# Per-token inverse root in the shared RMS-norm helper `rsqrt_steps`, moved from GpSimd to ScalarE

A Trainium2 kernel in Tile, reviewed for correctness before it was run.

## The reference

~~~python
import jax
import jax.numpy as jnp
from jax import lax
import numpy as np
D_MODEL = 1024
BATCH = 1
SEQ = 512
DEPTH = 1
PLE_DIM = 256
D_FF = 2816
N_HEADS = 8
N_KV_HEADS = 2
HEAD_DIM = 64
HEADS_PER_GROUP = N_HEADS // N_KV_HEADS
NSA_WIDTH = N_HEADS * HEAD_DIM
KV_WIDTH = N_KV_HEADS * HEAD_DIM
S5_WIDTH = D_MODEL - NSA_WIDTH
S5_GROUP = 16
S5_GROUPS = S5_WIDTH // S5_GROUP
S5_STATE = 64
CMP_LEN = 32
CMP_STRIDE = 16
CMP_HIDDEN = 256
SEL_BLOCK = 64
SEL_TOPK = 16
WINDOW = 512
Q_BLOCK = 128
ROPE_THETA = 10000.0
RMS_EPS = 1e-6
NEG = -1e30
BIG = 1e9
IN_COLS = NSA_WIDTH + 6 * KV_WIDTH + 3 * N_HEADS + S5_WIDTH
kernel_name = "hybrid_nsa_s5_macaron_block"
def rmsnorm(x, g):
    xf = x.astype(jnp.float32)
    y = xf * lax.rsqrt(jnp.mean(xf * xf, axis=-1, keepdims=True) + RMS_EPS)
    return (y * g.astype(jnp.float32)).astype(x.dtype)
def swiglu(x, w1, w3, w2):
    return (jax.nn.silu(x @ w1) * (x @ w3)) @ w2
def rope(x, pos):
    half = HEAD_DIM // 2
    inv = ROPE_THETA ** (-jnp.arange(half, dtype=jnp.float32) / half)
    ang = pos[:, None] * inv[None, :]
    cos = jnp.cos(ang)[None, :, None, :]
    sin = jnp.sin(ang)[None, :, None, :]
    xf = x.astype(jnp.float32)
    x1, x2 = xf[..., :half], xf[..., half:]
    return jnp.concatenate([x1 * cos - x2 * sin, x1 * sin + x2 * cos], axis=-1).astype(x.dtype)
def masked_softmax(s, mask):
    s = jnp.where(mask, s, NEG)
    m = jnp.max(s, axis=-1, keepdims=True)
    e = jnp.where(mask, jnp.exp(s - m), 0.0)
    return e / jnp.maximum(jnp.sum(e, axis=-1, keepdims=True), 1e-30)
def compress(kv, pe, w1, w2):
    B, L = kv.shape[:2]
    n_cmp = (L - CMP_LEN) // CMP_STRIDE + 1
    tok = jnp.arange(n_cmp)[:, None] * CMP_STRIDE + jnp.arange(CMP_LEN)[None, :]
    blk = kv[:, tok] + pe[None, None, :, None, :]
    blk = jnp.transpose(blk, (0, 1, 3, 2, 4)).reshape(B, n_cmp, N_KV_HEADS, CMP_LEN * HEAD_DIM)
    return jax.nn.gelu(blk @ w1) @ w2
def nsa_attention(q, k_cmp, v_cmp, k_slc, v_slc, k_win, v_win, gates, pe_k, pe_v, wk1, wk2, wv1, wv2):
    B, L = q.shape[:2]
    G, HPG, DK = N_KV_HEADS, HEADS_PER_GROUP, HEAD_DIM
    n_cmp = (L - CMP_LEN) // CMP_STRIDE + 1
    n_sel = L // SEL_BLOCK
    n_qb = L // Q_BLOCK
    top_k = min(SEL_TOPK, n_sel)
    scale = DK ** -0.5
    kc = compress(k_cmp, pe_k, wk1, wk2)
    vc = compress(v_cmp, pe_v, wv1, wv2)
    c_start = jnp.arange(n_cmp) * CMP_STRIDE
    c_end = c_start + CMP_LEN - 1
    s_start = jnp.arange(n_sel) * SEL_BLOCK
    overlap = ((c_start[:, None] < s_start[None, :] + SEL_BLOCK)
               & (c_start[:, None] + CMP_LEN > s_start[None, :])).astype(jnp.float32)
    ks_blk = jnp.transpose(k_slc.reshape(B, n_sel, SEL_BLOCK, G, DK), (0, 3, 1, 2, 4))
    vs_blk = jnp.transpose(v_slc.reshape(B, n_sel, SEL_BLOCK, G, DK), (0, 3, 1, 2, 4))
    kw_pad = jnp.pad(k_win, ((0, 0), (WINDOW, 0), (0, 0), (0, 0)))
    vw_pad = jnp.pad(v_win, ((0, 0), (WINDOW, 0), (0, 0), (0, 0)))
    b_ix = jnp.arange(B)[:, None, None, None]
    g_ix = jnp.arange(G)[None, :, None, None]
    blk_ids = jnp.arange(n_sel)
    q_blocks = jnp.transpose(q.reshape(B, n_qb, Q_BLOCK, G, HPG, DK), (1, 0, 2, 3, 4, 5))
    g_blocks = jnp.transpose(gates.reshape(B, n_qb, Q_BLOCK, G, HPG, 3), (1, 0, 2, 3, 4, 5))
    def one_block(args):
        c, qc, gc = args
        t = c * Q_BLOCK + jnp.arange(Q_BLOCK)
        s = jnp.einsum('bqghd,bcgd->bghqc', qc, kc).astype(jnp.float32) * scale
        p_cmp = masked_softmax(s, c_end[None, :] <= t[:, None])
        o_cmp = jnp.einsum('bghqc,bcgd->bqghd', p_cmp.astype(vc.dtype), vc)
        imp = jnp.einsum('bghqc,cs->bgqs', p_cmp, overlap)
        cur = (t // SEL_BLOCK)[:, None]
        valid = blk_ids[None, :] <= cur
        forced = (blk_ids[None, :] == 0) | (blk_ids[None, :] == cur) | (blk_ids[None, :] == cur - 1)
        score = jnp.where(valid & forced, BIG, jnp.where(valid, imp, -BIG))
        _, idx = lax.top_k(score, top_k)
        k_sel = ks_blk[b_ix, g_ix, idx]
        v_sel = vs_blk[b_ix, g_ix, idx].reshape(B, G, Q_BLOCK, top_k * SEL_BLOCK, DK)
        s = jnp.einsum('bqghd,bgqkrd->bghqkr', qc, k_sel).astype(jnp.float32) * scale
        s = s.reshape(B, G, HPG, Q_BLOCK, top_k * SEL_BLOCK)
        kpos = (idx[..., None] * SEL_BLOCK + jnp.arange(SEL_BLOCK)).reshape(B, G, 1, Q_BLOCK, top_k * SEL_BLOCK)
        p_slc = masked_softmax(s, kpos <= t[:, None])
        o_slc = jnp.einsum('bghqn,bgqnd->bqghd', p_slc.astype(v_sel.dtype), v_sel)
        start = c * Q_BLOCK
        k_w = lax.dynamic_slice_in_dim(kw_pad, start, WINDOW + Q_BLOCK, axis=1)
        v_w = lax.dynamic_slice_in_dim(vw_pad, start, WINDOW + Q_BLOCK, axis=1)
        spos = start - WINDOW + jnp.arange(WINDOW + Q_BLOCK)
        dist = t[:, None] - spos[None, :]
        wmask = (spos[None, :] >= 0) & (dist >= 0) & (dist < WINDOW)
        s = jnp.einsum('bqghd,bsgd->bghqs', qc, k_w).astype(jnp.float32) * scale
        p_win = masked_softmax(s, wmask)
        o_win = jnp.einsum('bghqs,bsgd->bqghd', p_win.astype(v_w.dtype), v_w)
        o = gc[..., 0:1] * o_cmp + gc[..., 1:2] * o_slc + gc[..., 2:3] * o_win
        return o.astype(qc.dtype)
    out = lax.map(one_block, (jnp.arange(n_qb), q_blocks, g_blocks))
    return jnp.transpose(out, (1, 0, 2, 3, 4, 5)).reshape(B, L, NSA_WIDTH)
def s5_mixer(u, a_re, a_im, log_dt, b_re, b_im, c_re, c_im, d_skip, w_glu, b_glu):
    B, L = u.shape[:2]
    f32 = jnp.float32
    uf = u.astype(f32).reshape(B, L, S5_GROUPS, S5_GROUP)
    lam = lax.complex(a_re.astype(f32), a_im.astype(f32))
    dt = jnp.exp(log_dt.astype(f32))[:, None]
    a_bar = jnp.exp(lam * dt)
    b_coef = (a_bar - 1.0) / lam
    bu_re = jnp.einsum('blgi,gni->blgn', uf, b_re.astype(f32))
    bu_im = jnp.einsum('blgi,gni->blgn', uf, b_im.astype(f32))
    bu = lax.complex(bu_re, bu_im) * b_coef
    a_seq = jnp.broadcast_to(a_bar, (1, L) + a_bar.shape)
    def combine(e1, e2):
        a1, x1 = e1
        a2, x2 = e2
        return a2 * a1, a2 * x1 + x2
    _, state = lax.associative_scan(combine, (a_seq, bu), axis=1)
    y = (jnp.einsum('blgn,gon->blgo', jnp.real(state), c_re.astype(f32))
         - jnp.einsum('blgn,gon->blgo', jnp.imag(state), c_im.astype(f32))
         + d_skip.astype(f32) * uf)
    y = jax.nn.gelu(y.reshape(B, L, S5_WIDTH))
    out = y * jax.nn.sigmoid(y @ w_glu.astype(f32) + b_glu.astype(f32))
    return out.astype(u.dtype)
def setup_inputs(seed: int = 0) -> dict:
    key = jax.random.key(seed)
    ks = jax.random.split(key, 40)
    f32 = jnp.float32
    def nrm(k, shape, fan_in):
        return jax.random.normal(k, shape, f32) * (fan_in ** -0.5)
    def gain(k, shape):
        return 1.0 + 0.05 * jax.random.normal(k, shape, f32)
    n_idx = jnp.arange(S5_STATE, dtype=f32)
    return {
        "x": jax.random.normal(ks[0], (BATCH, SEQ, D_MODEL), f32),
        "p": jax.random.normal(ks[1], (DEPTH, BATCH, SEQ, PLE_DIM), f32),
        "norm_ffn1": gain(ks[2], (DEPTH, D_MODEL)),
        "ffn1_w1": nrm(ks[3], (DEPTH, D_MODEL, D_FF), D_MODEL),
        "ffn1_w3": nrm(ks[4], (DEPTH, D_MODEL, D_FF), D_MODEL),
        "ffn1_w2": nrm(ks[5], (DEPTH, D_FF, D_MODEL), D_FF),
        "norm_mix": gain(ks[6], (DEPTH, D_MODEL)),
        "w_in": nrm(ks[7], (DEPTH, D_MODEL, IN_COLS), D_MODEL),
        "cmp_pe_k": 0.1 * jax.random.normal(ks[8], (DEPTH, CMP_LEN, HEAD_DIM), f32),
        "cmp_pe_v": 0.1 * jax.random.normal(ks[9], (DEPTH, CMP_LEN, HEAD_DIM), f32),
        "cmp_wk1": nrm(ks[10], (DEPTH, CMP_LEN * HEAD_DIM, CMP_HIDDEN), CMP_LEN * HEAD_DIM),
        "cmp_wk2": nrm(ks[11], (DEPTH, CMP_HIDDEN, HEAD_DIM), CMP_HIDDEN),
        "cmp_wv1": nrm(ks[12], (DEPTH, CMP_LEN * HEAD_DIM, CMP_HIDDEN), CMP_LEN * HEAD_DIM),
        "cmp_wv2": nrm(ks[13], (DEPTH, CMP_HIDDEN, HEAD_DIM), CMP_HIDDEN),
        "s5_a_re": -0.5 + 0.01 * jax.random.normal(ks[14], (DEPTH, S5_GROUPS, S5_STATE), f32),
        "s5_a_im": jnp.pi * n_idx + 0.01 * jax.random.normal(ks[15], (DEPTH, S5_GROUPS, S5_STATE), f32),
        "s5_log_dt": jax.random.uniform(ks[16], (DEPTH, S5_GROUPS), f32, jnp.log(0.001), jnp.log(0.1)),
        "s5_b_re": nrm(ks[17], (DEPTH, S5_GROUPS, S5_STATE, S5_GROUP), 2 * S5_GROUP),
        "s5_b_im": nrm(ks[18], (DEPTH, S5_GROUPS, S5_STATE, S5_GROUP), 2 * S5_GROUP),
        "s5_c_re": nrm(ks[19], (DEPTH, S5_GROUPS, S5_GROUP, S5_STATE), S5_STATE),
        "s5_c_im": nrm(ks[20], (DEPTH, S5_GROUPS, S5_GROUP, S5_STATE), S5_STATE),
        "s5_d": jax.random.normal(ks[21], (DEPTH, S5_GROUPS, S5_GROUP), f32),
        "s5_w_glu": nrm(ks[22], (DEPTH, S5_WIDTH, S5_WIDTH), S5_WIDTH),
        "s5_b_glu": 0.01 * jax.random.normal(ks[23], (DEPTH, S5_WIDTH), f32),
        "w_out": nrm(ks[24], (DEPTH, D_MODEL, D_MODEL), D_MODEL),
        "norm_ffn2": gain(ks[25], (DEPTH, D_MODEL)),
        "ffn2_w1": nrm(ks[26], (DEPTH, D_MODEL, D_FF), D_MODEL),
        "ffn2_w3": nrm(ks[27], (DEPTH, D_MODEL, D_FF), D_MODEL),
        "ffn2_w2": nrm(ks[28], (DEPTH, D_FF, D_MODEL), D_FF),
        "norm_ple": gain(ks[29], (DEPTH, D_MODEL)),
        "w_ple_gate": nrm(ks[30], (DEPTH, D_MODEL, D_MODEL), D_MODEL),
        "w_ple": nrm(ks[31], (DEPTH, PLE_DIM, D_MODEL), PLE_DIM),
        "norm_final": gain(ks[32], (D_MODEL,)),
    }
def reference(x, p, norm_ffn1, ffn1_w1, ffn1_w3, ffn1_w2, norm_mix, w_in,
              cmp_pe_k, cmp_pe_v, cmp_wk1, cmp_wk2, cmp_wv1, cmp_wv2,
              s5_a_re, s5_a_im, s5_log_dt, s5_b_re, s5_b_im, s5_c_re, s5_c_im, s5_d,
              s5_w_glu, s5_b_glu, w_out, norm_ffn2, ffn2_w1, ffn2_w3, ffn2_w2,
              norm_ple, w_ple_gate, w_ple, norm_final):
    B, L = x.shape[:2]
    pos = jnp.arange(L, dtype=jnp.float32)
    split_at = [NSA_WIDTH + k * KV_WIDTH for k in range(7)] + [NSA_WIDTH + 6 * KV_WIDTH + 3 * N_HEADS]
    h = x
    for i in range(DEPTH):
        h = h + 0.5 * swiglu(rmsnorm(h, norm_ffn1[i]), ffn1_w1[i], ffn1_w3[i], ffn1_w2[i])
        z = rmsnorm(h, norm_mix[i]) @ w_in[i]
        q, kc, vc, ksl, vsl, kw, vw, g, u = jnp.split(z, split_at, axis=-1)
        kvshape = (B, L, N_KV_HEADS, HEAD_DIM)
        q = rope(q.reshape(B, L, N_HEADS, HEAD_DIM), pos)
        kc = rope(kc.reshape(kvshape), pos)
        ksl = rope(ksl.reshape(kvshape), pos)
        kw = rope(kw.reshape(kvshape), pos)
        gates = jax.nn.sigmoid(g.reshape(B, L, N_HEADS, 3))
        o_nsa = nsa_attention(q, kc, vc.reshape(kvshape), ksl, vsl.reshape(kvshape), kw, vw.reshape(kvshape),
                              gates, cmp_pe_k[i], cmp_pe_v[i], cmp_wk1[i], cmp_wk2[i], cmp_wv1[i], cmp_wv2[i])
        o_s5 = s5_mixer(u, s5_a_re[i], s5_a_im[i], s5_log_dt[i], s5_b_re[i], s5_b_im[i],
                        s5_c_re[i], s5_c_im[i], s5_d[i], s5_w_glu[i], s5_b_glu[i])
        h = h + jnp.concatenate([o_nsa, o_s5], axis=-1) @ w_out[i]
        h = h + 0.5 * swiglu(rmsnorm(h, norm_ffn2[i]), ffn2_w1[i], ffn2_w3[i], ffn2_w2[i])
        gate = jax.nn.sigmoid(rmsnorm(h, norm_ple[i]) @ w_ple_gate[i])
        h = h + gate * (p[i] @ w_ple[i])
    return rmsnorm(h, norm_final)
_drawn_inputs = setup_inputs
def setup_inputs(seed=0):
    import zlib
    import numpy as np
    out = dict(_drawn_inputs(seed))
    spreads = {}
    factors = {'norm_ffn1': 2.824,
     'norm_mix': 3.902,
     'cmp_pe_k': 8.0,
     'cmp_pe_v': 3.495,
     's5_a_re': 200.0,
     's5_a_im': 88.848,
     's5_log_dt': 90.536,
     's5_b_re': 172.032,
     's5_b_im': 182.336,
     's5_c_re': 182.944,
     's5_c_im': 180.944,
     's5_b_glu': 64.0,
     'norm_ffn2': 3.192,
     'norm_ple': 200.0}
    for name, (base, spread) in spreads.items():
        noise = np.random.default_rng([zlib.crc32(name.encode()), seed]).standard_normal(out[name].shape)
        drawn = base * np.exp(spread * noise) if base else spread * noise
        out[name] = jnp.asarray(drawn.astype(out[name].dtype))
    for name, factor in factors.items():
        out[name] = (out[name] * factor).astype(out[name].dtype)
    return out
~~~

## The kernel before

This version passed the check below.

Parts that the change does not touch are left out, as marked.

~~~python
import math
from contextlib import ExitStack
import numpy as np
import concourse.bass as bass
import concourse.tile as tile
from concourse import mybir
from concourse._compat import with_exitstack
F32 = mybir.dt.float32
FR = mybir.dt.float32r
BF = mybir.dt.bfloat16
I32 = mybir.dt.int32
AF = mybir.ActivationFunctionType
OP = mybir.AluOpType
AX = mybir.AxisListType
D_MODEL = 1024
SEQ = 512
PLE_DIM = 256
D_FF = 2816
KT = D_MODEL // 128
FT_N = D_FF // 128
CHUNKS = [range(0, 6), range(6, 12), range(12, 17), range(17, 22)]
UNIT = 1024
NEG = -1e30
MAGIC = 12582912.0
LOG2E = 1.4426950408889634
NG = 32
GC = 4
NCH = NG // GC
# ... lines 29 to 37 left out
FFN_ORDER = _ffn_order()
# ... lines 39 to 53 left out
UNIT_W = _unit_widths()
UNIT_OFF = np.concatenate([[0], np.cumsum(UNIT_W)]).tolist()
@with_exitstack
def block_kernel(ctx: ExitStack, tc: tile.TileContext, a: dict, out: bass.AP):
    nc = tc.nc
    V, S, G, PE = nc.vector, nc.scalar, nc.gpsimd, nc.tensor
    PS = bass.MemoryType.PSUM
    pers = ctx.enter_context(tc.tile_pool(name="pers", bufs=1, side="right"))
    ring = ctx.enter_context(tc.tile_pool(name="ring", bufs=1, side="right"))
    psum = ctx.enter_context(tc.tile_pool(name="psum", bufs=2, space=PS))
    dram = ctx.enter_context(tc.tile_pool(name="dram", bufs=1, space=bass.MemoryType.DRAM))
    def pad(pool, n):
        if n:
            pool.tile([128, n // 4], F32, name="pad", bufs=1)
    def bank(tag, shape=(128, 512), dt=F32):
        return psum.tile(list(shape), dt, tag=tag, name="ps_" + tag)
    h = pers.tile([128, KT, SEQ], F32, name="h")
    pad(pers, PADS[0])
    xv = a["xT"].rearrange("(k p) t -> p k t", p=128)
    gains = pers.tile([128, 4, KT], F32, name="gains")
# ... lines 74 to 76 left out
    def load_unit(i, q):
        w = UNIT_W[i]
        if more and i % (4 + more[1]) >= 4:
            raw = more[0].tile([128, UNIT], F32, tag="raw", name="raw", bufs=more[1])
        else:
            raw = ring.tile([128, UNIT], F32, tag="raw", name="raw", bufs=4)
# ... lines 83 to 89 left out
    for k in range(KT):
        nc.sync.dma_start(h[:, k, :], xv[:, k, :])
        if k == 2:
            nc.sync.dma_start(raw0[:, 512:1024], src0[:, 512:1024])
    load_unit(1, nc.sync)
    load_unit(2, nc.sync)
    load_unit(3, nc.sync)
    ident = pers.tile([128, 128], F32, name="ident")
    nc.gpsimd.dma_start(ident, a["ident"])
    identb = pers.tile([128, 128], BF, name="identb")
    G.tensor_copy(identb, ident)
    ones = pers.tile([128, 128], F32, name="ones")
    G.memset(ones, 1.0)
    def mm(o, lhsT, rhs, start, stop, **kw):
        return PE.matmul(o, lhsT, rhs, start=start, stop=stop, **kw)
    early = bank("D", (128, 128))
    for _ in range(WARM):
        mm(early, ones, ones, True, True)
    unit_i = [0]
    def unit(raw_only=False, keep=None):
        i = unit_i[0]
        unit_i[0] += 1
        w = UNIT_W[i]
        if i not in raws:
            load_unit(i, nc.sync)
        raw = raws.pop(i)
        if raw_only:
            return raw
        return split(raw, (slice(0, 512), slice(512, w)) if i == 0 else (slice(0, w),), keep)
    def split(raw, parts=(slice(0, UNIT),), keep=None):
        pool, n = (keep, 5) if keep else (ring, 3)
        hi = pool.tile([128, UNIT], FR, tag="hi", name="hi", bufs=n)
        lo = pool.tile([128, UNIT], FR, tag="lo", name="lo", bufs=n)
        for c in parts:
            S.copy(hi[:, c], raw[:, c])
            V.tensor_tensor(lo[:, c], raw[:, c], hi[:, c].bitcast(F32), OP.subtract)
        return hi, lo
    def mm3(o, wh, wl, xh, xl, first, last):
        mm(o, wh, xh, first, False)
        mm(o, wh, xl, False, False)
        mm(o, wl, xh, False, last)
    xpool = ctx.enter_context(tc.tile_pool(name="xpool", bufs=1))
    npool = ctx.enter_context(tc.tile_pool(name="npool", bufs=1, side="right"))
    class Norm:
        def __init__(self, gi, pool):
            self.gi = gi
            self.xh = pool.tile([128, KT, SEQ], FR, tag="xh", name="xh")
            self.xl = pool.tile([128, KT, SEQ], FR, tag="xl", name="xl")
            self.acc = npool.tile([128, SEQ], F32, tag="acc", name="acc", bufs=1)
        def split_k(self, k):
            g = gains[:, self.gi, k:k + 1]
            S.activation(self.xh[:, k, :], h[:, k, :], AF.Copy, scale=g)
            V.scalar_tensor_tensor(self.xl[:, k, :], h[:, k, :], g, self.xh[:, k, :].bitcast(F32),
                                   OP.mult, OP.subtract)
        def square(self, k, adder, sq=None):
            if k == 0:
                S.activation(self.acc, h[:, k, :], AF.Square)
            else:
                if sq is None:
                    sq = npool.tile([128, SEQ], F32, tag="sq", name="sq", bufs=1)
                S.activation(sq, h[:, k, :], AF.Square)
                adder.tensor_tensor(self.acc, self.acc, sq, OP.add)
        def feed(self, k):
            self.split_k(k)
            self.square(k, V)
        def finish(self):
            self.ri, pb = rsqrt_rows([self.acc], 4)
            self.rb = npool.tile([128, SEQ], F32, tag="rb", name="rb", bufs=1)
            V.tensor_copy(self.rb, pb)
        def quarter(self, r, c):
            ks, cs = slice(4 * r, 4 * r + 4), slice(256 * c, 256 * c + 256)
            return self.xh[:, ks, cs], self.xl[:, ks, cs]
        def restate(self, rows, t, pool):
            self.row = lambda k: rows[k]
            def held(n):
                hi = pool.tile([128, 4, 256], FR, name=f"sh{n}")
                lo = pool.tile([128, 4, 256], FR, name=f"sl{n}")
                S.copy(hi, t)
                V.tensor_tensor(lo, t, hi.bitcast(F32), OP.subtract)
                return hi, lo
            def combine(dst, x, y, op):
                for i in range(2):
                    V.tensor_tensor(dst(i), x(i), y(i), op)
            def quarter(r, c):
                return lambda i: rows.pair(4 * r + 2 * i)[:, :, 256 * c:256 * c + 256]
            def tq(i):
                return t[:, 2 * i:2 * i + 2]
            for k in range(KT):
                V.scalar_tensor_tensor(rows[k], h[:, k, :], gains[:, self.gi, k:k + 1], self.rb, OP.mult, OP.mult)
                if k % 2:
                    yield
            combine(tq, quarter(0, 1), quarter(0, 0), OP.subtract)
            yield
            self.t1 = held(1)
            combine(tq, tq, quarter(1, 1), OP.subtract)
            yield
            self.t2 = held(2)
            combine(tq, tq, quarter(1, 0), OP.add)
            yield
            self.t4 = held(4)
            combine(quarter(0, 1), quarter(0, 1), quarter(1, 1), OP.subtract)
            self.t3 = self.quarter(0, 1)
            yield
        def resplit(self, k):
            S.copy(self.xh[:, k], self.row(k))
            V.tensor_tensor(self.xl[:, k], self.row(k), self.xh[:, k].bitcast(F32), OP.subtract)
    class Rows:
        def __init__(self, tiles):
            self.pairs = [tiles[0][:, 0:2], tiles[0][:, 2:4], *tiles[1:]]
        def pair(self, k):
            return self.pairs[k // 2]
        def __getitem__(self, k):
            return self.pairs[k // 2][:, k % 2]
    class Scaled(Norm):
        def __init__(self, gi, pool):
            self.gi = gi
            self.acc = npool.tile([128, SEQ], F32, tag="acc", name="acc", bufs=1)
        def feed(self, k):
            self.square(k, V)
        def spread(self, tmp, xpool, pool, pb):
            self.rb = pb
            self.xh, self.xl = (xpool.tile([128, KT, SEQ], FR, tag=n, name=n) for n in ("xh", "xl"))
            xs = [tmp() for _ in range(KT // 2)]
            def row(k):
                return xs[k // 2][:, k % 2]
            def scale(k):
                V.scalar_tensor_tensor(row(k), h[:, k, :], gains[:, self.gi, k:k + 1], pb, OP.mult, OP.mult)
                S.copy(self.xh[:, k], row(k))
            for k in range(KT + 1):
                if k < KT:
                    scale(k)
                if k:
                    V.tensor_tensor(self.xl[:, k - 1], row(k - 1), self.xh[:, k - 1].bitcast(F32), OP.subtract)
            def quarter(r, c, i):
                return xs[2 * r + i][:, :, 256 * c:256 * c + 256]
            def combine(n, a, b, op):
                t = tmp().rearrange("p a (b c) -> p (a b) c", c=256)
                for i in range(2):
                    V.tensor_tensor(t[:, 2 * i:2 * i + 2], a(i), b(i), op)
                hi = pool.tile([128, 4, 256], FR, name=f"sh{n}")
                lo = pool.tile([128, 4, 256], FR, name=f"sl{n}")
                S.copy(hi, t)
                V.tensor_tensor(lo, t, hi.bitcast(F32), OP.subtract)
                return (hi, lo), lambda i: t[:, 2 * i:2 * i + 2]
            q = {(r, c): (lambda i, r=r, c=c: quarter(r, c, i)) for r in range(2) for c in range(2)}
            self.t1, t1 = combine(1, q[0, 1], q[0, 0], OP.subtract)
            self.t2, t2 = combine(2, t1, q[1, 1], OP.subtract)
            self.t4, _ = combine(4, q[1, 0], t2, OP.add)
            self.t3, _ = combine(3, q[0, 1], q[1, 1], OP.subtract)
    def rsqrt_rows(parts, nb):
        steps = rsqrt_steps(parts, nb)
        next(steps)
        return next(steps)
    def rsqrt_steps(parts, nb):
        st = bank("D", (128, 4))[:, :nb]
        for b in range(nb):
            for i, t in enumerate(parts):
                mm(st[:, b:b + 1], t[:, b * 128:(b + 1) * 128], ones[:, 0:1], i == 0, i == len(parts) - 1)
        ms, ri, t = (npool.tile([128, 4], F32, tag=n, name=n, bufs=2)[:, :nb] for n in ("ms", "ri", "nt"))
        V.tensor_scalar(ms, st, 1.0 / D_MODEL, 1e-6, OP.mult, OP.add)
        G.tensor_tensor(ri, ms, negh[:, :nb], OP.pow)
        V.tensor_tensor(t, ri, ri, OP.mult)
        V.scalar_tensor_tensor(t, t, -0.5, ms, OP.mult, OP.mult)
        V.scalar_tensor_tensor(ri, t, 1.5, ri, OP.add, OP.mult)
        dg = npool.tile([128, 4, 128], F32, tag="dg", name="dg")[:, :nb]
        for b in range(nb):
            V.tensor_scalar(dg[:, b, :], ident, ri[:, b:b + 1], None, OP.mult)
        yield
        pb = bank("D")[:, :nb * 128]
        mm(pb, ones, dg.rearrange("p b t -> p (b t)"), True, True)
        yield ri, pb
    def dump_h():
        for k in range(KT):
            nc.sync.dma_start(out.rearrange("(k p) t -> p k t", p=128)[:, k, :], h[:, k, :])
    negh = pers.tile([128, 4], F32, name="negh")
    G.memset(negh, -0.5)
    def ffn(nrm, done, plain, xp, hp, fp, bg=None, first=None, restate=None):
        fast = not bg
        if True:
            hid = {}
            def hidden(f, t3):
                hq = hp.tile([128, 2, SEQ], FR, tag="hq", name="hq")
                hh, hl = hq[:, 0], hq[:, 1]
                S.copy(hh, t3)
                V.tensor_tensor(hl, t3, hh.bitcast(F32), OP.subtract)
                hid[f] = (hh, hl)
            def prepare(f):
                i = unit_i[0]
                r0, r1 = unit(True), unit(True)
                a0, a1 = (r.rearrange("p (b c) -> p b c", b=2) for r in (r0, r1))
                src = a["wpack"][128 * UNIT_OFF[i]:128 * UNIT_OFF[i + 1]].rearrange("(p c) -> p c", c=UNIT)
                nc.gpsimd.dma_start(a0[:, 1], src[:, 0:512], accum_op=OP.add)
                yield split(r0)
                V.tensor_tensor(a0[:, 1], a0[:, 1], a1[:, 0], OP.add)
                V.tensor_tensor(a0[:, 0], a0[:, 0], a0[:, 1], OP.subtract)
                yield split(r0)
                yield split(r1)
                nc.gpsimd.dma_start(a1[:, 1], a0[:, 1], accum_op=OP.add)
                sh, sl = (xp.tile([128, 512], FR, tag=n, name=n) for n in ("ah", "al"))
                S.copy(sh, a1[:, 1])
                V.tensor_tensor(sl, a1[:, 1], sh.bitcast(F32), OP.subtract)
                yield sh, sl
            def mul(o, w, half, x, first=False):
                for k in range(4):
                    sl = slice(512 * half + k * 128, 512 * half + (k + 1) * 128)
                    for i, (a_, b_) in enumerate(((0, 0), (0, 1), (1, 0))):
                        mm(o, w[a_][:, sl], x[b_][:, k], first and k + i == 0, k == 3 and i == 2,
                           skip_group_check=True)
            def copied(n, o, bufs):
                t = fp.tile([128, 256], F32, tag=n, name=n, bufs=bufs)
                S.copy(t, o)
                return t
            lo, hi = slice(0, 256), slice(256, 512)
            def begin(f):
                e = {"prep": prepare(f)}
                pend[f] = e
                u0 = next(e["prep"])
                if f - plain < 2:
                    held.append(bank("B"))
                    mm(held[-1], u0[0][:, :128], nrm.xh[:, 0], True, True, skip_group_check=True)
                e["zu"] = held[(f - plain) % 2][:, lo]
                e["zx"] = bank("A")[:, lo]
                mul(e["zx"], u0, 0, nrm.quarter(0, 0), True)
                S.copy(e["zu"], e["zx"])
                yield
                e["zw"] = bank("D")[:, lo]
                mul(e["zw"], u0, 1, nrm.t3, True)
                e["p7"] = copied("p7", e["zw"], 2)
            pend, held = {}, []
            def up_fast(f, after):
                if f not in pend:
                    for _ in begin(f):
                        pass
                e = pend.pop(f)
                zu, zx, zw, p7, prep = (e[n] for n in ("zu", "zx", "zw", "p7", "prep"))
                nxt = begin(f + 1) if after else iter(())
                u1 = next(prep)
                mul(zu, u1, 1, nrm.t2)
                pu = copied("pu", zu, 1)
                u2 = next(prep)
                mul(zw, u2, 0, nrm.t4)
                t1 = fp.tile([128, SEQ], F32, tag="t1", name="t1", bufs=2 if fast else 1)
                t3 = fp.tile([128, SEQ], F32, tag="t3", name="t3")
                V.tensor_tensor(t3[:, lo], zw, pu, OP.subtract)
                s4 = next(prep)
                next(nxt, None)
                mul(zu, u1, 0, nrm.t1)
                V.tensor_tensor(t3[:, hi], p7, zu, OP.subtract)
                mul(zx, u2, 1, nrm.quarter(1, 0))
                S.activation(t1[:, lo], zx, AF.Silu)
                next(nxt, None)
                mul(zu, s4, 0, nrm.quarter(1, 1))
                S.activation(t1[:, hi], zu, AF.Silu)
                V.tensor_tensor(t3, t1, t3, OP.mult)
                hidden(f, t3)
            def up(f):
                if f >= plain:
                    return up_fast(f, f + 1 < FT_N and f not in [c[0] for c in CHUNKS[1:]])
                wu = [first if f == 0 and first else unit(), unit()]
                z = [bank("C"), bank("C")] if f == 2 else [bank("A"), bank("B")]
                both = [(j, k) for j in range(2) for k in range(KT)]
                if fast and f == 0:
                    both = [(j, k) for k in range(KT) for j in range(2)]
                resplit = restate and f == plain - 1
                if resplit:
                    for _ in restate:
                        pass
                    both = [(j, k) for k in range(KT) for j in range(2)]
                for j, k in both:
                    sl = slice(k * 128, (k + 1) * 128)
                    mm3(z[j], wu[j][0][:, sl], wu[j][1][:, sl], nrm.xh[:, k, :], nrm.xl[:, k, :],
                        k == 0, k == KT - 1)
                    if resplit and j:
                        nrm.resplit(k)
                if not hasattr(nrm, "rb"):
                    nrm.finish()
                t1 = fp.tile([128, SEQ], F32, tag="t1", name="t1", bufs=2 if fast else 1)
                t3 = fp.tile([128, SEQ], F32, tag="t3", name="t3")
                if fast:
                    S.activation(t1, z[0], AF.Silu)
                    V.tensor_tensor(t3, t1, z[1], OP.mult)
                else:
                    V.tensor_tensor(t1, z[0], nrm.rb, OP.mult)
                    S.activation(t1, t1, AF.Silu)
                    V.tensor_tensor(t3, z[1], nrm.rb, OP.mult)
                    V.tensor_tensor(t3, t1, t3, OP.mult)
                hidden(f, t3)
                if restate and f and not resplit:
                    for _ in range(4):
                        next(restate, None)
            def aside(n):
                for _ in range(n if bg else 0):
                    next(bg, None)
            def down(fl, last):
                n = len(fl)
                cur = None
                for m in range(KT):
                    o = bank("C")
                    for j, f in enumerate(fl):
                        q = (m * n + j) % 8
                        if q == 0:
                            cur = unit()
                        sl = slice(q * 128, (q + 1) * 128)
                        mm3(o, cur[0][:, sl], cur[1][:, sl], *hid[f], j == 0, j == n - 1)
                    V.scalar_tensor_tensor(h[:, m, :], o, 0.5, h[:, m, :], OP.mult, OP.add)
                    if last:
                        done(m)
                    elif m == KT - 2:
                        for _ in begin(fl[-1] + 2):
                            pass
                    if not last:
                        aside((2 - m % 2) * (m > 4 or fl[0] > 0))
            for kind, i in FFN_ORDER:
                if kind == "up":
                    up(i)
                    aside(SMALL.get(i, int(i > 7)))
                else:
                    down(CHUNKS[i], i == len(CHUNKS) - 1)
    fd = dram.tile([128, NG, 128], F32, tag="s5f", name="s5f")
    td = dram.tile([128, NG, 2, 64], F32, tag="s5t", name="s5t")
    s5o = dram.tile([128, NG, 256], F32, tag="s5o", name="s5o")
    md, gd = (s5o[:, :, i:j] for i, j in ((0, 128), (128, 256)))
    r8 = pers.tile([128, NG], F32, name="r8")
    def s5_constants(sp):
        if True:
            def t32(name, n=1):
                return sp.tile([128, n, NG], F32, name=name) if n > 1 else sp.tile([128, NG], F32, name=name)
            prm = t32("prm", 3)
            nc.sync.dma_start(prm, a["s5_prm"])
            bx = sp.tile([128, 2, NG, 16], F32, tag="bx", name="bx")
            nc.sync.dma_start(bx, a["s5_b"])
            cx = sp.tile([128, 2, NG, 16], F32, name="cx")
            nc.sync.dma_start(cx, a["s5_c"])
            dk = sp.tile([16, NG], F32, name="dk")
            nc.sync.dma_start(dk, a["s5_dT"])
            sgn = sp.tile([128, 2], F32, name="sgn")
# ... lines 426 to 428 left out
            def exp(dst, src, w):
                xc, kk, f, p = (sp.tile([128, w], F32, tag=f"ex{i}", name=f"ex{i}") for i in range(4))
                ii = sp.tile([128, w], I32, tag="exi", name="exi")
# ... lines 432 to 443 left out
            PI = (3.140625, 9.67502593994140625e-4, 1.50995798977e-7)
# ... lines 445 to 461 left out
            J = 7
            phs = sp.tile([128, 4, J, NG], F32, tag="bt", name="phs")
# ... lines 464 to 489 left out
            us = sp.tile([128, 2, 4, NG], F32, tag="bt", name="us")
# ... lines 491 to 524 left out
            b2 = sp.tile([128, 2, NG, 16], F32, name="b2")
            bt = sp.tile([128, NG, 16], F32, tag="bt", name="bt")
# ... lines 527 to 538 left out
            zero = sp.tile([128, 112], F32, name="zz")
# ... lines 540 to 551 left out
            def rotated(kept, c, n, name, x, y, sub):
                t = kept[c] = sp.tile([128, 8, n, 16], F32, tag=f"big{c % 2}", name=name)
                u = sp.tile([128, 8, n, 16], F32, tag="bt", name="bt")
# ... lines 555 to 560 left out
            def turn_f(c):
                fs = sp.tile([128, 8, 128], F32, tag="bx", name="fs")
# ... lines 563 to 569 left out
            def make_m(c):
# ... lines 571 to 573 left out
                kt = sp.tile([16, 8, 128], F32, tag="bx", name="kt")
# ... lines 575 to 581 left out
                dd = sp.tile([16, 8, 16], F32, tag="dd", name="dd")
# ... lines 583 to 601 left out
            for c in range(2):
                gs_ = slice(16 * c, 16 * c + 16)
                tct = sp.tile([128, 16, 2, 64], F32, tag="big0", name="tcs")
                tcs = tct.rearrange("p g a c -> p a g c")
                w1 = sp.tile([128, 2, 16, 32], F32, tag="bx", name="w1")
# ... lines 607 to 630 left out
    pace = ctx.enter_context(tc.tile_pool(name="pace", bufs=1, side="right"))
# ... lines 632 to 641 left out
    with tc.tile_pool(name="s5c", bufs=1, side="right", reuse_waits="tile") as sp:
        bg = s5_constants(sp)
        xt = sp.tile([128, 4, 256], F32, tag="bt", name="xt")
        with (tc.tile_pool(name="xpool1", bufs=1, reuse_waits="tile") as x1,
              tc.tile_pool(name="ffn", bufs=2, side="right", reuse_waits="tile") as fp1):
            pad(x1, XSHIFT)
            with tc.tile_pool(name="hid", bufs=7, reuse_waits="tile") as hp1:
                hp1.tile([128, (512 - XSHIFT) // 4], F32, name="pad", bufs=1)
                rows = Rows([sp.tile([128, 4, SEQ], F32, tag="big0", name="xn")] +
                            [hp1.tile([128, 2, SEQ], F32, tag="hq", name="xn") for _ in range(2)])
# ... lines 652 to 662 left out
    ud = dram.tile([512, 8, 64], F32, tag="ud", name="ud")
    qd = dram.tile([2, 128, 2, SEQ], F32, tag="qd", name="qd")
    kd = dram.tile([128, 2, SEQ], F32, tag="kd", name="kd")
    kcd = dram.tile([64, 2, SEQ], F32, tag="kcd", name="kcd")
    vcd = dram.tile([2, 64, SEQ], F32, tag="vcd", name="vcd")
    def mixer(ctx):
        mp = ctx.enter_context(tc.tile_pool(name="mix", bufs=1, reuse_waits="tile"))
        KA = mp.tile([128, 4, SEQ], FR, name="KA")
        KB = mp.tile([128, 4, SEQ], FR, name="KB")
        VL = mp.tile([128, 4, 4, 128], FR, name="VL")
        VLc = mp.tile([128, 2, 128], FR, name="VLc")
        KAc = mp.tile([128, 192], FR, name="KAc")
        KBc = mp.tile([128, 160], FR, name="KBc")
        gp1 = mp.tile([128, 4, 24], F32, name="gp1")
        maskq = mp.tile([128, 128], BF, name="maskq")
        maskk = mp.tile([128, 128], BF, name="maskk")
        cmq = mp.tile([128, 4, 32], BF, name="cmq")
        cmk = mp.tile([128, SEQ], BF, name="cmk")
        for dst, n in ((maskq, "maskq"), (maskk, "maskk"), (cmq, "cmaskq"), (cmk, "cmaskk")):
            G.dma_start(dst, a[n])
        sel = mp.tile([48, 8], F32, name="sel")
        nc.scalar.dma_start(sel, a["sel"])
        orow = mp.tile([64, 3], F32, name="orow")
        nc.scalar.dma_start(orow, a["orow"])
        pe = mp.tile([128, 2, 16], F32, name="pe")
        nc.scalar.dma_start(pe, a["pe"])
        w2 = mp.tile([128, 2, 2, 64], F32, name="w2")
        nc.scalar.dma_start(w2, a["cmp_w2"])
        bglu = mp.tile([128, 4], F32, name="bglu")
# ... lines 692 to 696 left out
        zero = mp.tile([128, 1], F32, name="zero")
        pad(mp, PADS[1])
        G.memset(zero, 0.0)
        tp = ctx.enter_context(tc.tile_pool(name="tmp", bufs=1, reuse_waits="tile"))
        s5x = ExitStack()
        s5w = s5x.enter_context(tc.tile_pool(name="s5w", bufs=2, reuse_waits="tile"))
# ... lines 703 to 713 left out
        def gelu2(o, x, w, tag):
            t = tp.tile([128, SEQ], F32, tag=tag, name="gt")[:, :w]
# ... lines 716 to 719 left out
        def s5_input():
            for m in range(4):
# ... lines 722 to 726 left out
                ut = mp.tile([128, 8, 64], F32, tag="ut", name="ut", bufs=2)
# ... lines 728 to 736 left out
        cosr = mp.tile([128, SEQ], F32, name="cosr")
        sinr = mp.tile([128, SEQ], F32, name="sinr")
        ropes = []
        for i in range(2):
            raw = tp.tile([128, SEQ], F32, tag=f"r{i + 1}", name="rope")
            nc.sync.dma_start(raw, a["rope"][:, i])
            ropes.append(raw)
        u8 = s5w.tile([128, NG, 64], F32, tag="u8", name="u8", bufs=1)
        zs = [s5w.tile([128, GC, 64], F32, name="z", bufs=1, tag=f"z{i}") for i in range(2)]
        for z in zs:
            G.memset(z[:, :, 0:1], 0.0)
        def s5_in(j):
            fi = s5w.tile([128, GC, 128], F32, tag="fi", name="fi", bufs=3)
            nc.sync.dma_start(fi, fd[:, GC * j:GC * j + GC])
            ti = s5w.tile([128, GC, 2, 64], F32, tag="ti", name="ti", bufs=3)
            nc.sync.dma_start(ti, td[:, GC * j:GC * j + GC])
            so = s5w.tile([128, GC, 256], F32, tag="so", name="so", bufs=3)
# ... lines 754 to 758 left out
            t1, t2 = (s5w.tile([128, GC, 64], F32, tag=n, name=n, bufs=1) for n in ("t1", "t2"))
# ... lines 760 to 763 left out
            vv = s5w.tile([128, GC, 64], F32, tag="vv", name="vv", bufs=1)
# ... lines 765 to 768 left out
            zt = s5w.tile([128, GC, 64], F32, tag="zt", name="zt", bufs=1)
# ... lines 770 to 784 left out
        def s5_back(m, yc):
# ... lines 786 to 788 left out
            if m < 2:
                yt = mp.tile([128, SEQ], F32, tag="ut", name="yt", bufs=2)
            else:
                yt = npool.tile([128, SEQ], F32, tag=("sq", "dg")[m - 2], name="yt", bufs=1)
# ... lines 793 to 795 left out
        def s5_all():
            pend = s5_in(0)
            yield
            for j in range(NCH):
                nxt = s5_in(j + 1) if j + 1 < NCH else None
                yield
                if j % 2 == 0:
                    ysb = s5w.tile([64, 8, 128], F32, tag="ysb", name="ysb", bufs=1)
# ... lines 804 to 808 left out
        def rotary(dst, tag):
# ... lines 810 to 812 left out
            a1, b1, a2, b2 = (tp.tile([128, SEQ], F32, tag=n, name=n) for n in ("r1", "rb1", "r2", "r3"))
# ... lines 814 to 822 left out
        def kq():
            yield from rotary(kd, "A")
            for b in range(4):
                kf = mp.tile([128, SEQ], F32, tag="ra", name="kf", bufs=2)
# ... lines 827 to 832 left out
        def cmp_kv():
            o = proj()
            ta = mp.tile([128, SEQ], F32, tag="ra", name="ra", bufs=2)
            tb = tp.tile([128, SEQ], F32, tag="rb1", name="rb1")
# ... lines 837 to 845 left out
            ta = mp.tile([128, SEQ], F32, tag="ra", name="ra", bufs=2)
# ... lines 847 to 849 left out
        def v_gates():
            wv = [unit() for _ in range(3)]
            for b in range(4):
                o = bank("A")
                ov = o[:, :280]
                for k in range(KT):
# ... lines 856 to 860 left out
                    mm(ov, nm.xl[:, k, xs], wt[0][:, sl], False, k == KT - 1)
                r1 = nm.ri[:, b:b + 1]
                pv = o[:, 0:256].rearrange("p (r d) -> p r d", r=4)
                S.activation(VL[:, b, :, 0:64], pv, AF.Copy, scale=r1)
# ... lines 865 to 870 left out
        def windows(src, i, dst):
            ev = []
            for g in range(2):
                st = tp.tile([128, SEQ], F32, tag=f"r{g + 1}", name="cst")
# ... lines 875 to 885 left out
        def cmp_all():
            kt = [tp.tile([128, SEQ], F32, tag=n, name="cs") for n in ("rb1", "r3")]
# ... lines 888 to 899 left out
            ht = tp.tile([128, SEQ], F32, tag="r3", name="ht")[:, :256]
# ... lines 901 to 904 left out
            hid = npool.tile([128, SEQ], F32, tag="acc", name="chid", bufs=1)[:, :256].rearrange("p (m c) -> p m c", m=2)
# ... lines 906 to 923 left out
        def glu():
# ... lines 925 to 930 left out
            for m in range(4):
# ... lines 932 to 938 left out
                sg = mp.tile([128, SEQ], F32, tag="ra", name="sg", bufs=2)
# ... lines 940 to 958 left out
        nmax = mp.tile([128, 4, 3, 8], F32, name="nmax")
        den = mp.tile([128, 4, 3, 8], F32, name="den")
        def scores(qb, env, pool, tags="B", stage=("ra", "ra")):
            nk = (qb + 1) * 128
            tq = slice(qb * 128, (qb + 1) * 128)
            QA = pool.tile([128, 8, 128], FR, tag="QA", name="QA", bufs=2)
            QB = pool.tile([128, 8, 128], FR, tag="QB", name="QB", bufs=2)
            for i, (hs, st) in enumerate(zip((slice(0, 4), slice(4, 8)), stage)):
                src = qd[i].rearrange("(h r) a t -> (r a) h t", h=4)[:, :, tq]
                if st == "ra":
                    qf = mp.tile([128, 4, 128], F32, tag=st, name="qf", bufs=2)
                else:
                    qf = tp.tile([128, 4, 128], F32, tag=st, name="qf")
# ... lines 972 to 979 left out
            yield
            nb = 2 if qb == 0 else 1
            n = 4 // (qb + 1) // nb
            KAg, KBg = (t.rearrange("p (r g) t -> p g r t", g=2) for t in (KA, KB))
            for j, (h0, b0) in enumerate((h0, b0) for half in range(2) for b0 in range(0, 2, nb)
                                         for h0 in range(4 * half, 4 * half + 4, n)):
                s_ = bank(tags[j % len(tags)])[:, :n * nb * nk].rearrange("p (h r k) -> p h r k", h=n, r=nb)
                for i in range(n):
                    g, rs = (h0 + i) // 4, slice(b0, b0 + nb)
                    mm(s_[:, i], QA[:, h0 + i], KAg[:, g, rs, :nk], i == 0, False, skip_group_check=True)
                    mm(s_[:, i], QB[:, h0 + i], KBg[:, g, rs, :nk], False, False, skip_group_check=True)
                mm(s_[:, :, :, nk - 128:], identb, maskq[:, None, None, :].to_broadcast([128, n, nb, 128]),
                   False, True, skip_group_check=True)
                mc, dc = (t[:, qb, 1 + b0:1 + b0 + nb, h0:h0 + n].rearrange("p r h -> p h r") for t in (nmax, den))
                V.tensor_reduce(mc, s_, AX.X, OP.max, negate=True)
                for i in range(n):
                    for r in range(nb):
                        S.activation(s_[:, i, r], s_[:, i, r], AF.Exp, bias=mc[:, i, r:r + 1], accum_out=dc[:, i, r:r + 1])
                yield
        def compressed(*qbs):
            for qb in qbs:
                QA, QB = envs[qb]["QA"], envs[qb]["QB"]
# ... lines 1002 to 1007 left out
                ec = ap_.tile([128, 8, 32], F32, tag="ec", name="ec", bufs=1)
# ... lines 1009 to 1017 left out
        def shifts(q0, q1):
            n = 24 * (q1 - q0)
            flat = "p q b h -> p (q b h)"
            t = tp.tile([128, SEQ], F32, tag="r3", name="lw")
# ... lines 1022 to 1047 left out
        def values(qb, env):
            tq = slice(qb * 128, (qb + 1) * 128)
            QA, QB = env["QA"], env["QB"]
            for g in range(2):
# ... lines 1052 to 1056 left out
                for i, (br, kb) in enumerate(blocks):
# ... lines 1058 to 1071 left out
                    e = ap_.tile([128, 512], F32, tag="e", name="e", bufs=3)
                    eh = ap_.tile([128, 512], FR, tag="eh", name="eh", bufs=4)
# ... lines 1074 to 1078 left out
                    el = ap_.tile([128, 512], FR, tag="el", name="el", bufs=4)
# ... lines 1080 to 1084 left out
                t = ap_.tile([64, 2, 2, 128], F32, tag="pt", name="pt", bufs=1)
                S.copy(t.rearrange("p a b q -> p (a b q)"), po[64:128])
                o2 = ap_.tile([128, 2, 128], F32, tag="o2", name="o2")
# ... lines 1088 to 1106 left out
        oh = xpool.tile([128, KT, SEQ], FR, tag="xh", name="oh")
        ol = xpool.tile([128, KT, SEQ], FR, tag="xl", name="ol")
# ... lines 1109 to 1118 left out
        ap_ = ctx.enter_context(tc.tile_pool(name="att", bufs=2, reuse_waits="tile"))
# ... lines 1120 to 1130 left out
        cc = tp.tile([128, SEQ], FR, tag="rb1", name="cc")[:, :192].rearrange("p (q a c) -> p q a c", q=4, a=2)
# ... lines 1132 to 1164 left out
    x2pool = x2.enter_context(tc.tile_pool(name="xpool2", bufs=1, reuse_waits="tile"))
    pad(x2pool, XSHIFT)
    x2pad = x2.enter_context(tc.tile_pool(name="xpad2", bufs=1))
    pad(x2pad, 512 - XSHIFT)
    hp2 = x2.enter_context(tc.tile_pool(name="hid2", bufs=7, reuse_waits="tile"))
    fp2 = x2.enter_context(tc.tile_pool(name="ffn2", bufs=2, reuse_waits="tile"))
    pp = fp2.tile([128, 2, 512], F32, name="pp", bufs=1)
    nc.sync.dma_start(pp, a["pT"].rearrange("(k p) t -> p k t", p=128))
    ph = fp2.tile([128, 2, 512], FR, name="ph", bufs=1)
    pls = [x2pool.tile([128, 512], FR, tag=n, name="pl") for n in ("ah", "al")]
# ... lines 1175 to 1184 left out
    pled = dram.tile([D_MODEL, SEQ], F32, tag="pled", name="pled")
    norm2 = rsqrt_steps([n2.acc], 4)
    for m in range(KT):
# ... lines 1188 to 1190 left out
        for k in range(2):
# ... lines 1192 to 1197 left out
            if (m, k) == NORM_AT[1]:
                _, pb2 = next(norm2)
                n2.spread(lambda: hp2.tile([128, 2, SEQ], F32, tag="hq", name="xn"), xpool, x2pool, pb2)
        et = fp2.tile([128, SEQ], F32, tag=("t1", "t3")[m % 2], name="et")
# ... lines 1202 to 1208 left out
    with tc.tile_pool(name="gate", bufs=2, reuse_waits="tile") as gp:
        pad(gp, PADS[2])
        gate_w = [unit()]
        gf = gp.tile([128, KT], F32, tag="gf", name="gf", bufs=1)
        gp.tile([128, PADS[3] // 4], F32, name="gpad", bufs=1)
        ple = gp.tile([128, KT, SEQ], F32, tag="ple", name="ple", bufs=1)
# ... lines 1215 to 1217 left out
        acc = npool.tile([128, SEQ], F32, tag="acc", name="accf", bufs=1)
        ov = out.rearrange("(k p) t -> p k t", p=128)
        HS = SEQ // 2
        def tile_of(m, cs, tag, first):
# ... lines 1222 to 1229 left out
            t = gp.tile([128, SEQ], F32, tag="gt", name="gt")[:, :n]
# ... lines 1231 to 1234 left out
        def squared(m, cs, last):
# ... lines 1236 to 1239 left out
            sq = gp.tile([128, SEQ], F32, tag="gsq", name="gsq")[:, :n]
# ... lines 1241 to 1262 left out
GATE_FULL = 5
PLAIN1 = 7
SMALL = {4: 3, 5: 3, 6: 3}
N_PLAIN = 2
NORM_AT = (2, 0), (4, 1)
XSHIFT = 224
FILL = 5
SIDE = 28
CT = "D"
H1 = 3
H2 = 9
VT = "CB", "CB", "C", "C"
ORDER = 3, 2
# ... lines 1276 to 1278 left out
PROJ = 12
WARM = 26
S1 = 32
DEBUG_STOP = None
PADS = 320, 0, 224, 24832
def _pack_weights(x):
# ... lines 1285 to 1288 left out
    def up_tile(w, f):
        add(w[:, f * 128:(f + 1) * 128].reshape(KT, 128, 128).transpose(1, 0, 2))
    def m_major(w, ms, ks):
        tiles = [w[k * 128:(k + 1) * 128, m * 128:(m + 1) * 128] for m in ms for k in ks]
        for i in range(0, len(tiles), 8):
            add(np.concatenate(tiles[i:i + 8], axis=1))
# ... lines 1295 to 1342 left out
def _rope_tables():
# ... lines 1344 to 1346 left out
    return np.tile(t, (4, 1, 1))
# ... lines 1348 to 1398 left out
def kernel(**inputs):
# ... lines 1400 to 1403 left out
    aps = {n: nc.dram_tensor("in_" + n, v.shape, mybir.dt.from_np(v.dtype), kind="ExternalInput").ap()
           for n, v in arrays.items()}
    out = nc.dram_tensor("out_0", (D_MODEL, SEQ), F32, kind="ExternalOutput").ap()
# ... lines 1407 to 1411 left out
~~~

## The change

`rsqrt_steps` turns column sums of squares into one scale per token, which every RMS norm of the block spreads over the partitions with a diagonal matmul. The change takes the elementwise power off GpSimd and produces the starting value with a ScalarE `Sqrt` activation on the `[128, nb]` statistics. The Newton step on VectorE that follows stays as it was and polishes the value to fp32 accuracy.

~~~diff
--- before.py
+++ after.py
@@ -246,9 +246,9 @@
             for i, t in enumerate(parts):
                 mm(st[:, b:b + 1], t[:, b * 128:(b + 1) * 128], ones[:, 0:1], i == 0, i == len(parts) - 1)
         ms, ri, t = (npool.tile([128, 4], F32, tag=n, name=n, bufs=2)[:, :nb] for n in ("ms", "ri", "nt"))
         V.tensor_scalar(ms, st, 1.0 / D_MODEL, 1e-6, OP.mult, OP.add)
-        G.tensor_tensor(ri, ms, negh[:, :nb], OP.pow)
+        S.activation(ri, ms, AF.Sqrt)
         V.tensor_tensor(t, ri, ri, OP.mult)
         V.scalar_tensor_tensor(t, t, -0.5, ms, OP.mult, OP.mult)
         V.scalar_tensor_tensor(ri, t, 1.5, ri, OP.add, OP.mult)
         dg = npool.tile([128, 4, 128], F32, tag="dg", name="dg")[:, :nb]
~~~

## The check

The check is the build for the chip, then a run in the instruction-level simulator with its race detector on. The run must end, and the outputs must be finite and agree with the reference within bounds. The ways it can end:

A. it passes
B. a data race: two accesses to the same memory (SBUF, PSUM or DRAM) that nothing orders, a PSUM bank conflict among them
C. a semaphore race: a wait that different increments can meet, or an increment or clear that is not ordered with a wait and can change what the wait sees
D. deadlock or hang: instructions wait on each other for ever, whether the build finds the cycle, the simulator stops, or the run times out
E. NaN or inf turns up in an output or on the way
F. wrong values: finite, but they differ from the reference by more than the check allows
G. a read of memory that was never written or still holds another tile's data, or an access out of bounds
H. the build refuses the kernel: no space, an operand or instruction that the hardware rules do not allow, or a check of the builder such as low-precision accumulation
I. the chip stops the program with an error

## The review, before the run

**Ordering and memory.** `ms` is written by `V.tensor_scalar(ms, st, ...)`, read by the new `S.activation(ri, ms, AF.Sqrt)`, and `ri` is then read and rewritten by VectorE. All are Tile tiles, so Tile supplies the semaphores between VectorE and ScalarE as it did between VectorE and GpSimd. Tags, `bufs=2` and shapes are unchanged. `st` in bank `D` is read only by VectorE, as before. No race, slot cycle or stale read appears.

**Build rules.** `ri` and `ms` are fp32 SBUF tiles of equal shape. Activations without an explicit bias already occur (`AF.Square`, `AF.Silu`). `Sqrt` is an ordinary table function, and the input is positive because of the `1e-6`. `negh` may now be written and never read, which is harmless. An extra table load costs only time.

**Numerics, the doubtful place.** The old line computed `ms ** -0.5`, since `negh` is memset to `-0.5`. The new line computes `ms ** +0.5`, and no reciprocal stands before or after it. The Trainium skill, "ScalarE: Activation LUTs", gives the replacement for `Rsqrt` as two operations: a VectorE reciprocal followed by `Sqrt`. Only the second is here.

The following lines do not repair this. They compute `t = ri*ri`, then `t = -0.5*t*ms`, then `ri = (t + 1.5)*ri`. That is the Newton step for an inverse root and needs a seed near `ms**-0.5`. With seed `sqrt(ms)` the result is `(1.5 - 0.5*ms²)*sqrt(ms)`.

- First norm: `x` is standard normal over 1024 columns, so `ms = 1 + d` with `d` about 0.044. The wrong formula gives `1 - 0.5d - 1.125d²` against the true `1 - 0.5d + 0.375d²`. They agree to first order, so FFN1 comes out nearly right.
- Mix norm: `norm_ffn1` is scaled by 2.824, so the two up-projections have variance near 8. The SwiGLU product has mean square near 28, and a quarter of it plus 1 gives `ms` near 8. The scale becomes `(1.5 - 32)*2.83`, about -86, where 0.354 is right. Every projection is about 240 times too large, with flipped sign.
- With the `norm_mix` factor 3.9, `z` has spread near 950. Gate logits and attention scores are far outside the range the exponentials were written for. If `gp1` holds one plus an exponential of the negated gate logit, as its name suggests, it already overflows here. That code is not shown.
- The S5 path alone is enough. `s5_log_dt` times 90 makes `dt` underflow to zero, so the state vanishes and `y` is about `gelu(d*u)`, in the hundreds. After `w_out`, `h` has rms around 300.
- FFN2 norm: `ms` near 9e4 gives a scale near `-0.5*8e9*300 = -1.2e12`. The normalised rows reach about 1e15, and the SwiGLU product about 1e30, so `h` is near 1e29 to 1e30.
- Gate norm: `S.activation(sq, h[:, k, :], AF.Square)`, or whichever square feeds that norm, exceeds 3.4e38 and becomes inf. Then `ms` and `ri` are infinite, and `V.tensor_scalar(dg[:, b, :], ident, ri[:, b:b + 1], None, OP.mult)` multiplies the zeros of `ident` by inf. That is NaN. The ones matmul spreads it to every partition, and it reaches the gate and the final norm.

No clamp is visible in the helper: `V.tensor_scalar(ms, ...)` only scales and adds epsilon. The growth is a power of about twelve in the rms of `h`, so the estimate can be off by a wide margin and still overflow.

**Least trust:** the seed line `S.activation(ri, ms, AF.Sqrt)` together with the unchanged Newton lines. Wrong but finite output would need `ms` to stay near 1 after FFN1, and the input factors exclude that.

Chances: A 1%, B 1%, C 0.5%, D 1%, E 88%, F 6%, G 0.5%, H 1.5%, I 0.5%.

Forecast: E

## The result

The version produced NaN or inf.

~~~text
NonfiniteError: dt.float32@gp1_3827_set:[[96, 128], [1, 96]]_acted has 5704 nonfinite elements, 46.41927083333333%
~~~

## Why

The fault is in `rsqrt_steps`. The removed line `G.tensor_tensor(ri, ms, negh[:, :nb], OP.pow)` raised `ms` to -0.5, because `negh` is memset to -0.5. The new line `S.activation(ri, ms, AF.Sqrt)` raises it to +0.5, and no reciprocal was added.

The unchanged lines that follow are a Newton step for an inverse root. They form `t = ri*ri`, then `t = -0.5*t*ms`, then `ri = (t + 1.5)*ri`. From a seed near `ms**-0.5` this polishes the seed. From `sqrt(ms)` it gives `(1.5 - 0.5*ms*ms)*sqrt(ms)`.

The first norm hides the error. `x` is standard normal, so `ms` is near 1, where both formulas give 1 and have the same slope. FFN1 therefore adds roughly the right amount to `h`.

The mix norm exposes it. With `norm_ffn1` scaled by 2.824, `ms` there is about 8. The wrong scale is about (1.5 - 32)*2.83 = -86, where 0.354 is right, so it is some 240 times too large. With the `norm_mix` gain near 3.9, columns of `z` that should spread by about 3.9 spread by about 950. `v_gates` takes that scale directly, in `r1 = nm.ri[:, b:b + 1]`.

The tool names a tile whose name contains `gp1`, of 128 by 96 elements. `gp1 = mp.tile([128, 4, 24], F32, name="gp1")` has that size: four query blocks of 24 gate columns. If an fp32 exponential of the logit or its negative fills it, overflow begins near 88.7. For a normal spread of 950, a fraction of about 46.3% lies beyond that on one side. The tool reports 5704 of 12288, or 46.4%. With the right scale the limit lies more than twenty spreads away.

No repair is shown. The smallest change with a run behind it restores the `pow` line, since that is the version before, which passed. To stay on ScalarE, compute `V.reciprocal(ri, ms)` and then `S.activation(ri, ri, AF.Sqrt)`; this is not run. Either cures the cause, because the Newton lines again receive an inverse root. Clamping the gate exponential would at most remove this message and would leave the formula of every norm wrong. The Newton lines and the diagonal matmul need no change.

The evidence does not settle which instruction wrote the nonfinite values, whether they are inf or NaN, or the exact gate formula, since those lines are left out. It also does not show whether the reciprocal form meets the error bounds.

## On a chip

Yes, a chip would also compute wrong norms: the skill page "ScalarE: Activation LUTs" defines the activation as the function of the scaled and biased input, so `Sqrt` gives the direct root there too, and the code has no reciprocal. That the same `gp1` elements become nonfinite on a chip is inferred from the size of the scale, not shown.

## The review in hindsight

The review was right. The deciding step was reading `negh` as -0.5 and then following the unchanged Newton lines with the new seed, which gave "`(1.5 - 0.5*ms²)*sqrt(ms)`". Evaluating it norm by norm separated a near-correct first norm from a mix norm about 240 times too large, which made a mild wrong-value outcome unlikely.

One point could be tighter, the place of failure. The review mentioned `gp1` conditionally ("it already overflows here"), which was fair because its code is not shown, and rested its main case on a longer chain through S5, FFN2 and the gate norm, whose powers of ten were rough. The run stopped at `gp1`. The review's own spread of 950, set against the fp32 exponential limit of about 88.7, would under the same assumption about `gp1` have predicted nearly half of its elements nonfinite.

## What to carry to other kernels

When one step of a chained formula is swapped for another function, check that the following lines still get the quantity they expect; one Newton step polishes a seed near the root and need not repair a distant one. Evaluate the old and new formulas at several magnitudes, because here they agree near 1 and part widely at 8. To replace an inverse root by `Sqrt` on ScalarE, include the VectorE reciprocal that the skill page "ScalarE: Activation LUTs" pairs with it.
